# A change to a kernel

A Trainium2 kernel in raw Bass. Each change is traced through the code before it is run; then its result is given, and at the end why.

## The inputs

From the reference program:

~~~python
D_MODEL = 2048
BATCH = 1
SEQ = 256
DEPTH = 1
DEC_BATCH = 8
DEC_SEQ = 1
PAST_LEN = 2048
PAGE_SIZE = 128
HEAD_DIM = 128
N_HEADS = D_MODEL // HEAD_DIM
N_HEADS_SB = N_HEADS // 4
N_HEADS_MEM = 4
N_HEADS_DIL = N_HEADS - N_HEADS_SB - N_HEADS_MEM
W_DIL = N_HEADS_DIL * HEAD_DIM
W_SB = N_HEADS_SB * HEAD_DIM
W_MEM = N_HEADS_MEM * HEAD_DIM
PROJ_W = 3 * W_DIL + 3 * W_SB + W_MEM
DIL_PATTERNS = ((128, 1), (512, 4), (2048, 16))
WIN_MAX = max(w for w, _ in DIL_PATTERNS)
N_MEM = 256
D_FF = ((8 * D_MODEL // 3 + 255) // 256) * 256
ROPE_THETA = 10000.0
RMS_EPS = 1e-6
HALF_STEP = 0.5
Q_BLOCK = 128
ATTN_SCALE = HEAD_DIM ** -0.5
SB_BIAS_INIT = -6.0
POOL_NUM, POOL_DEN = 5, 4
kernel_name = 'hymba_dilated_stickbreak_memory_decoder_step'
~~~

The reference program's inputs, by name, type and shape:

~~~text
x_prompt: float32 [1, 256, 2048]
x_sample: float32 [8, 1, 2048]
mem_prompt: float32 [1, 256, 2048]
cache_win_k: float32 [1, 8, 2048, 8, 128]
cache_win_v: float32 [1, 8, 2048, 8, 128]
cache_sb_k: float32 [1, 160, 128, 4, 128]
cache_sb_v: float32 [1, 160, 128, 4, 128]
cache_mem_k: float32 [1, 8, 256, 4, 128]
cache_mem_v: float32 [1, 8, 256, 4, 128]
page_table: int32 [8, 16]
g_ffn1_pre: float32 [1, 2048]
w_ffn1_gu: float32 [1, 2048, 11264]
w_ffn1_down: float32 [1, 5632, 2048]
g_ffn1_post: float32 [1, 2048]
g_mix_pre: float32 [1, 2048]
w_in: float32 [1, 2048, 5120]
sb_bias: float32 [1, 4]
g_mem: float32 [1, 2048]
w_mem_kv: float32 [1, 2048, 1024]
g_out_a: float32 [1, 1024]
g_out_b: float32 [1, 512]
g_out_m: float32 [1, 512]
w_out: float32 [1, 2048, 2048]
g_mix_post: float32 [1, 2048]
g_ffn2_pre: float32 [1, 2048]
w_ffn2_gu: float32 [1, 2048, 11264]
w_ffn2_down: float32 [1, 5632, 2048]
g_ffn2_post: float32 [1, 2048]
~~~

## The kernel

This version passes the check below. Parts that the changes do not touch are left out, as marked.

~~~python
from contextlib import ExitStack
import numpy as np
import concourse.bass as bass
from concourse import mybir
F32 = mybir.dt.float32
F32R = mybir.dt.float32r
I32 = mybir.dt.int32
ACT = mybir.ActivationFunctionType
ALU = mybir.AluOpType
AX = mybir.AxisListType
P = 128
D_MODEL = 2048
SEQ = 256
DEC = 8
TOK = SEQ + DEC
KT = D_MODEL // P
D_FF = 5632
FF_STEPS = D_FF // 512
PAST = 2048
PAGE = 128
PAGES = PAST // PAGE
HD = 128
H_WIN, H_SB, H_MEM = 8, 4, 4
HEADS = H_WIN + H_SB + H_MEM
W_WIN, W_SB, W_MEM = H_WIN * HD, H_SB * HD, H_MEM * HD
N_MEM = 256
SCALE = HD ** -0.5
# ... lines 28 to 38 left out
G_MEM, G_PRE1, G_POST1, G_PREM, G_OUT, G_POSTM, G_PRE2, G_POST2 = range(0, 128, 16)
IN_GROUPS = [6, 7, 0, 1, 9, 2, 3, 4, 5, 8]
Q_GROUPS = {0: H_WIN, 2: 0, 3: 4, 4: H_WIN + H_SB}
KV_GROUPS = {1: 8, 5: 0, 6: 4, 7: 12, 8: 16, 9: 20}
# ... lines 43 to 45 left out
WIN_PARTS = [(1920, 1, 128), (0, 16, 96), (1536, 4, 96)]
TILES_B = PAGES // 2 + 3 + 1
# ... lines 48 to 54 stand in the diff
        return divmod(t, PAGES // 2)
# ... lines 56 to 70 stand in the diff
    first, last = TILES * i // (HEADS + 1), TILES * (i + 1) // (HEADS + 1)
    at = (first, first + 2, first + 4, last)
    return range(at[part], at[part + 1])
def decoder_step(nc, x_prompt, x_sample, mem_prompt, win_k, win_v, sb_k, sb_v, mem_k, mem_v, page_table,
                 gains, w_gu, w_down, w_in, sb_bias, w_mem_kv, w_out, consts, outs):
    (y_prompt, y_sample, nwk_p, nwv_p, nsk_p, nsv_p, nmk_p, nmv_p, nwk_s, nwv_s, nsk_s, nsv_s) = outs
    with ExitStack() as ctx:
        def sb(name, shape, dt=F32, where=ctx):
            return where.enter_context(nc.sbuf_tensor(name, shape, dt))
        def sem(name):
            return ctx.enter_context(nc.semaphore(name))
        raw = sb("raw", [P, RAW_SLOTS, 4, 512])
        wh = sb("wh", [P, UNIT_SLOTS, 2, 512], F32R)
        wl = sb("wl", [P, UNIT_SLOTS, 2, 512], F32R)
        with ExitStack() as part:
# ... lines 86 to 91 stand in the diff
        G = sb("G", [P, P])
        ident = sb("ident", [P, P])
        ones = sb("ones", [P, P])
# ... lines 95 to 97 left out
        win_count = sb("win_count", [P, 2, SEQ])
        sb_mask = sb("sb_mask", [P, 2, SEQ])
# ... lines 100 to 105 stand in the diff
        pages = sb("pages", [1, DEC * PAGES], I32)
        root = sb("root", [P, TOK])
        r_pre = sb("r_pre", [P, TOK])
        r_post = sb("r_post", [P, TOK])
        with ExitStack() as part:
            late_rows = sb("late_rows", [P, 2, 512], F32, part)
        sq = sb("sq", [P, 2, TOK])
        acc = sb("acc", [P, 3, TOK])
        with ExitStack() as part:
# ... lines 115 to 125 stand in the diff
        with ExitStack() as part:
            qT = sb("qT", [P, HEADS, TOK], F32, part)
        y = sb("y", [P, KT, TOK])
# ... lines 129 to 162 left out
        mem_sum = sb("mem_sum", [P, 2])
        mem_r = sb("mem_r", [P, 2])
        ps = [ctx.enter_context(nc.psum_tensor(f"ps{i}", [P, 512], F32)) for i in range(8)]
# ... lines 166 to 168 left out
        first_loaded, const_loaded, rows_loaded, mem_loaded = sem("first_loaded"), sem("const_loaded"), sem("rows_loaded"), sem("mem_loaded")
# ... lines 170 to 172 left out
        NORMS = ["ffn1", "post1", "mix", "out_a", "out_b", "out_m", "postm", "ffn2", "post2"]
        PREPS = ["mem", "ffn1", "mix", "out", "ffn2"]
        squared = {s: sem(f"squared_{s}") for s in NORMS}
# ... lines 176 to 182 stand in the diff
        g_read, silu_done, gate_ready, u_read, hh_made, hl_made, y_added = (
            [sem(f"{n}{l}") for l in range(2)]
            for n in ("g_read", "silu_done", "gate_ready", "u_read", "hh_made", "hl_made", "y_added"))
# ... lines 186 to 197 left out
        v_loaded = [sem(f"v_loaded{i}") for i in range(V_SLOTS)]
        x_parked, x_back, sample_sq = (sem(n) for n in ("x_parked", "x_back", "sample_sq"))
        UPDATES = ["mix", "ffn2", "end"]
        y_scaled = {s: sem(f"y_scaled_{s}") for s in UPDATES}
        sq_made = {s: sem(f"sq_made_{s}") for s in ("post1", "mix", "postm", "ffn2", "post2")}
        pages_summed = sem("pages_summed")
        k_used = sem("k_used")
        v_weighed, sum_taken, sum_picked = sem("v_weighed"), sem("sum_taken"), sem("sum_picked")
# ... lines 206 to 211 left out
        mem_stored, y_stored = sem("mem_stored"), sem("y_stored")
        rows_stored = [sem(f"rows_stored{i}") for i in range(4)]
        sample_out = sem("sample_out")
# ... lines 215 to 221 stand in the diff
        def unit_of(chunk):
            return 2 * chunk
        def raw_unit(c):
            chunk, n = divmod(c, 2)
            beside = CH_IN <= chunk < CH_IN + 8 or CH_OUT <= chunk < CH_OUT + 8
            return raw[:, chunk % RAW_SLOTS, n:4:2] if beside else raw[:, chunk % RAW_SLOTS, 2 * n:2 * n + 2]
# ... lines 228 to 233 stand in the diff
            return 4 * g + j if g < 2 else (4 * (g - 2) + j) % 6
        def is_sb(h):
            return H_WIN <= h < H_WIN + H_SB
        def per_head(ap, n):
            return ap.rearrange("p (b h) -> p b h", h=n)
        def halves(ap):
# ... lines 240 to 254 stand in the diff
            def load_const(tile, src):
                sp.dma_start(tile, src).then_inc(const_loaded, 16)
            def load_chunk(n, slot, src, first=False):
                if not first:
                    sp.wait_ge(lo_made, 2 * n - 6)
                sp.dma_start(raw[:, slot], src).then_inc(w_loaded[slot], 16)
            def load_pair(n, c, weights, cols, first=False):
                if not first:
                    sp.wait_ge(lo_made, 2 * n - 6)
                src = weights.rearrange("(k p) (g n) -> p g k n", p=P, n=512)[:, cols, 2 * c:2 * c + 2]
                sp.dma_start(raw[:, n % RAW_SLOTS].rearrange("p (g k) n -> p g k n", g=2), src
                             ).then_inc(w_loaded[n % RAW_SLOTS], 16)
            def load_neighbours(n, c, weights, col):
                sp.wait_ge(lo_made, 2 * n - 6)
                src = weights.rearrange("(k p) n -> p k n", p=P)[:, 2 * c:2 * c + 2, 512 * col:512 * col + 1024]
                sp.dma_start(raw[:, n % RAW_SLOTS].rearrange("p (k g) n -> p k (g n)", g=2), src
                             ).then_inc(w_loaded[n % RAW_SLOTS], 16)
            for tile, src in ((gain_rows, gains), (ident, consts["ident"]), (ones, consts["ones"])):
                sp.dma_start(tile[:], src).then_inc(first_loaded, 16)
            for t in range(2):
                sp.dma_start(x_rows[:, t], x_prompt[0, P * t:P * t + P]).then_inc(rows_loaded, 16)
            sp.dma_start(xs_rows[:], x_sample[:, 0]).then_inc(rows_loaded, 16)
# ... lines 277 to 283 left out
            load_const(tri[:], consts["tri"])
            load_const(cosT[:], consts["cos"])
            load_const(sinT[:], consts["sin"])
            load_const(win_count[:], consts["win_count"])
# ... lines 288 to 293 stand in the diff
                wgu = w_gu[l][0].rearrange("(k p) n -> p k n", p=P)
                wdn = w_down[l][0].rearrange("(k p) n -> p k n", p=P)
                def gate_up(i, n):
                    for half in range(2):
# ... lines 298 to 317 left out
            def load_in(n):
# ... lines 319 to 325 left out
                if n < 40:
                    src, col = win_, IN_GROUPS[g]
                else:
                    src, col = wout, g - 10
                load_chunk(CH_IN + n, c, src[:, 4 * c:4 * c + 4, 512 * col:512 * col + 512])
            def load_tile(b, k, dst, done, pool, window, memory):
                if k < PAGES // 2:
                    for j in range(2):
                        page = sp.value_load(pages[0:1, bass.ds(b * PAGES + (2 * k + j), 1)])
                        sp.dma_start(dst[:, 512 * j:512 * j + 512],
                                     pool[0][bass.ds(page, 1)].rearrange("a p h d -> p (a h d)")
                                     ).then_inc(done, 16)
                elif k < TILES_B - 1:
                    at, step, n = WIN_PARTS[k - PAGES // 2]
                    src = window[0][bass.ds(b, 1)][:, at:at + step * (n - 1) + 1:step]
                    sp.dma_start(dst[0:n], src.rearrange("a p h d -> p (a h d)")).then_inc(done, 32)
                else:
                    src = memory[0][bass.ds(b, 1)].rearrange("a (t p) h d -> p (a t) (h d)", p=P)
                    sp.dma_start(dst.rearrange("p (t n) -> p t n", t=2), src).then_inc(done, 32)
            def load_keys(t):
                b, k = key_tile(t)
                if t >= K_SLOTS:
                    sp.wait_ge(k_used, t - K_SLOTS + 1)
# ... lines 349 to 355 stand in the diff
            sp.wait_ge(squared["mix"], KT)
            sp.wait_ge(xl_ready["mix"], KT)
            sp.dma_start(x_park, xT[:].rearrange("p k t -> p (k t)")).then_inc(x_parked, 16)
            for n in range(10, 12):
                load_in(n)
            sp.wait_ge(x_parked, 16)
# ... lines 362 to 369 left out
            for t in range(t, TILES):
# ... lines 371 to 394 stand in the diff
                pe.wait_ge(lo_made, v + 1)
                for j in range(4):
                    if first and guard is not None:
                        guard(j)
                    out = ps[bank[j] if isinstance(bank, list) else bank + j][:, 0:width]
                    for kk in range(2):
# ... lines 401 to 404 left out
                        mm = pe.matmul(out, w_lo, rh(k0 + kk), start=False, stop=last and kk == 1)
                    if last and j < 3:
                        mm.then_inc(done, 1)
                mm.then_inc(unit_used, 1)
# ... lines 409 to 430 left out
            def sum_partitions(name, bank, a=0, width=TOK):
                pe.wait_ge(squared[name], {"out_a": H_WIN, "out_b": H_SB, "out_m": H_MEM}.get(name, KT))
                pe.matmul(ps[bank][:, 0:width], ones[:], acc[:, a, 0:width], start=True, stop=True
                          ).then_inc(summed, 1)
# ... lines 435 to 453 left out
            def ffn(l, base, name, guard_g, guard_u, bank_free):
# ... lines 455 to 467 left out
                def down(i, par, v, end=False):
                    def guard(q, j):
                        if q >= 2:
                            pe.wait_ge(y_added[l], i * 16 + (16 + 4 * (q - 2) + j + 1))
                        elif end:
                            pe.wait_ge(y_added[l], i * 16 + (8 + 4 * q + j + 1))
# ... lines 474 to 484 left out
                for pair in range(0, (FF_STEPS - 1) // 2):
                    i = pair * 2 + 1
                    for a in range(2):
                        v = i * 24 + (u0 - 8 + 24 * a)
# ... lines 489 to 497 stand in the diff
            ffn(0, CH_FFN1, "ffn1", lambda j: None, lambda j: None, lambda: pe.wait_ge(turn_read, KT))
            u_mem = unit_of(CH_MEM)
            def value_unit(c):
                v, slot = u_mem + 2 * c + 1, (2 * c + 1) % UNIT_SLOTS
                pe.wait_ge(lo_made, v + 1)
                for t in range(2):
                    if c == 0:
                        pe.wait_ge(y_added[0], 16 * FF_STEPS + 12 + t + 1)
                    out = ps[4 + t][:]
                    for kk in range(2):
# ... lines 508 to 511 left out
                        mm = pe.matmul(out, x_lo, wh[:, slot, kk], start=False, stop=c == 7 and kk == 1)
                    if c == 7 and t == 0:
                        mm.then_inc(memv_done, 1)
                mm.then_inc(unit_used, 1)
# ... lines 516 to 523 left out
            def turn_memory_keys():
                pe.wait_ge(rooted, nth("post1"))
                pe.wait_ge(memk_read, 4)
                for t in range(2):
                    for h in range(H_MEM):
                        mm = pe.transpose(ps[6 + t][:, P * h:P * h + P], memkT[:, h, P * t:P * t + P], ident[:])
# ... lines 530 to 613 left out
            def turn(i):
# ... lines 615 to 618 left out
                if H_WIN <= h < H_WIN + H_SB:
# ... lines 620 to 622 left out
                    mm = pe.matmul(out[:, SEQ:512], tri[:], spent[:, SEQ:512], start=True, stop=True)
                else:
                    for kt in range(2):
                        for qt in range(2):
                            mm = pe.transpose(ps[bank][:, SEQ * kt + P * qt:SEQ * kt + P * qt + P],
                                              sm[:, i % 2, qt, P * kt:P * kt + P], ident[:])
                mm.then_inc(c_made, 1)
            def weigh(i):
# ... lines 631 to 634 left out
                for kt in range(2):
# ... lines 636 to 640 left out
                    mm = pe.matmul(ps[4][:, 0:SEQ], val, pT[:, i % 2, kt], start=kt == 0, stop=kt == 1)
                mm.then_inc(o_done, 1)
            pe.wait_ge(kv_rows_made, 18)
            score(0)
            score(1)
            def weigh_values(t):
# ... lines 647 to 656 stand in the diff
                    elif k < MEM_TILE:
                        pe.wait_ge(p_ready, 3)
                        c = k - PAGES // 2
                        q, first, last = j, c == 0, c == 2
                        by = zw[0:n, 2 * c + j].rearrange("p b h -> p (b h)")
# ... lines 662 to 668 stand in the diff
                for h in range(HEADS):
                    kind = 0 if is_sb(h) else 1 + h // 4 if h < H_WIN else 3
                    at = HD * (h % 4)
                    mm = pe.matmul(ps[7][:, DEC * h:DEC * h + DEC], sums[:, 0 if is_sb(h) else 1, at:at + HD],
                                   pick[:, kind, h % 4:4 * DEC:4], start=True, stop=True)
                mm.then_inc(sum_picked, 1)
# ... lines 675 to 698 left out
            two_groups(u_out, TOK, (4, 0), (out_done, out_done),
                       (lambda j: wait_one(j, o_read, HEADS), lambda j: wait_one(j, rooted, nth("out_m"))),
                       xl_ready["out"], lambda: None)
            for g in range(2, 4):
                group(u_out + 8 * g, TOK, 4 * ((g + 1) % 2), out_done,
                      lambda j: pe.wait_ge(out_read, 4 * (g - 2) + j + 1))
# ... lines 705 to 724 stand in the diff
                if isinstance(i, int):
                    c, i = i * per + c, 0
# ... lines 727 to 735 left out
            def upper(name, k, ready, n, gain):
                act.wait_ge(ready, n)
                src = qT if name == "out" else mem_space if name == "mem" else xT
                width = N_MEM if name == "mem" else TOK
                scale = 1.0 if gain is None else G[:, gain + k:gain + k + 1]
                act.activation(xh[:, k, 0:width], src[:, k, 0:width], ACT.Copy, scale=scale
                               ).then_inc(xh_ready[name], 1)
            def take_root(name, bank, size, before, half=False, width=TOK):
                act.wait_ge(summed, nth(name))
                if before is not None:
                    act.wait_ge(r_ready, nth(before))
                f = 4.0 if half else 1.0
                act.activation(root[:, 0:width], ps[bank][:, 0:width], ACT.Sqrt, scale=f / size,
                               bias=eps[:, 1:2] if half else eps[:, 0:1]).then_inc(rooted, 1)
            def root_beside(name, before):
                act.wait_ge(summed, nth(name))
                if before is not None:
                    act.wait_ge(r_ready, nth(before))
                act.activation(root[:, 0:512 - TOK], ps[0][:, TOK:512], ACT.Sqrt, scale=1.0 / D_MODEL, bias=eps[:, 0:1])
                act.activation(root[:, 512 - TOK:TOK], ps[1][:, TOK:2 * TOK + TOK - 512], ACT.Sqrt,
                               scale=1.0 / D_MODEL, bias=eps[:, 0:1]).then_inc(rooted, 1)
# ... lines 757 to 765 stand in the diff
                        square(name, k, xT)
            act.wait_ge(eps_ready, 2)
            act.activation(mem_r[:], eps[:], ACT.Copy)
# ... lines 769 to 775 left out
            def square_memory(t):
# ... lines 777 to 779 left out
                act.activation(mem_square[:], mem_space[:, :, P * t:P * t + P], ACT.Square,
                               accum_out=mem_sum[:, t:t + 1]).then_inc(mem_squared, 1)
# ... lines 782 to 799 left out
            def ffn(l, base, name, ready, ready_n, gain, before):
# ... lines 801 to 824 left out
                for pair in range(0, (FF_STEPS - 1) // 2):
                    i = pair * 2 + 1
                    for a in range(2):
# ... lines 828 to 838 left out
                        for c in range(16, 24):
                            split(at + c, i)
# ... lines 841 to 846 stand in the diff
                    if l == 0:
                        memory_upper(4 + q)
                    if q >= 1:
                        for k in range(4 * q - 4, 4 * q):
# ... lines 851 to 858 stand in the diff
                if c < 8:
                    act.wait_ge(unit_used, u_mem + 2 * c + 2)
                    upper_pair("mix", c, x_ready["mix"], 0, G_PREM)
# ... lines 862 to 868 left out
            for c in range(8):
                split(u_in + 2 * c + AHEAD)
                if c == 0:
                    for t in range(2):
                        act.wait_ge(memk_turned, t + 1)
                        act.activation(mem_out[:, t], ps[6 + t][:], ACT.Copy).then_inc(mem_rows_made, 1)
# ... lines 875 to 987 left out
            for i, (name, n) in enumerate((("out_a", W_WIN), ("out_b", W_SB), ("out_m", W_MEM))):
                act.wait_ge(summed, nth(name))
                act.wait_ge(banks_open, 1)
                act.activation(r_heads[i][:], ps[i][:, 0:TOK], ACT.Sqrt, scale=1.0 / n, bias=eps[:, 0:1]
                               ).then_inc(rooted, 1)
# ... lines 993 to 1001 left out
            for g in range(2, 4):
                for c in range(8):
                    split(u_out + 8 * g + c + AHEAD)
                    for k in ([c] if g == 2 else [8 + c // 2] if c % 2 == 1 else []):
                        square("postm", k, y, out_read, k + 1)
            for k in range(12, 16):
# ... lines 1008 to 1015 stand in the diff
            def step(ins):
                nonlocal steps
                ins.then_inc(dve_step, 1)
                steps += 1
            def settle():
                dve.wait_ge(dve_step, steps)
# ... lines 1022 to 1029 left out
            def lower(name, k, gain):
                dve.wait_ge(xh_ready[name], k + 1)
                src = qT if name == "out" else mem_space if name == "mem" else xT
# ... lines 1033 to 1041 left out
            def invert(name, dst, width=TOK):
                dve.wait_ge(rooted, nth(name))
                dve.reciprocal(dst[:, 0:width], root[:, 0:width]).then_inc(r_ready, 1)
# ... lines 1045 to 1061 left out
            def update_pair(name, c, gain):
                if c < 8:
                    for k in (2 * c, 2 * c + 1):
                        dve.scalar_tensor_tensor(out=y[:, k], in0=y[:, k], scalar=G[:, gain + k:gain + k + 1],
                                                 in1=r_post[:], op0=ALU.mult, op1=ALU.mult
                                                 ).then_inc(y_scaled[name], 1)
            def ffn(l, base, name, gain, post_gain, then, bring_in=None):
# ... lines 1069 to 1135 left out
                v = u0 - 8 + 24 * FF_STEPS
                for q in range(4):
                    split(v + 2 * q + AHEAD)
                    split(v + 2 * q + 1 + AHEAD)
# ... lines 1140 to 1148 stand in the diff
                split(u_mem + 2 * c + AHEAD)
                if c == 3:
                    update_pair("mix", 0, G_POST1)
                    update_pair("mix", 1, G_POST1)
# ... lines 1153 to 1157 left out
                if c == 2:
                    invert("post1", r_post)
                    dve.wait_ge(r_ready, nth("post1"))
# ... lines 1161 to 1194 left out
            def add_turned(n, half):
# ... lines 1196 to 1200 left out
                dve.tensor_tensor(part, part, swap[:, 2 * half:2 * half + 2], ALU.add).then_inc(roped, 1)
            def take_scores(t):
# ... lines 1203 to 1207 left out
                for j in range(2):
                    for h in range(4):
# ... lines 1210 to 1216 left out
                        ins = dve.tensor_tensor_reduce(at, ps[bank][0:n, HD * h:HD * h + HD], at, 1.0, 0.0,
                                                       ALU.mult, ALU.add, z)
                ins.then_inc(k_used, 1)
            step(dve.memset(zw[:], FAR))
# ... lines 1221 to 1227 stand in the diff
            for t in range(SB_TILES):
                take_scores(t)
# ... lines 1230 to 1237 left out
            dve.tensor_tensor(per_head(small[:, 0, 0:64], H_WIN), heads_first(qT[:, 0:H_WIN, SEQ:TOK]),
                              heads_first(kv[:, 0:H_WIN, SEQ:TOK]), ALU.mult).then_inc(new_prod, 1)
# ... lines 1240 to 1345 left out
            def mask_weights(i):
                dve.wait_ge(s_weight, 2 + i - H_WIN)
                out = pT[:, i % 2].rearrange("p t q -> p (t q)")
                dve.tensor_tensor(out, out, sb_mask[:].rearrange("p t s -> p (t s)"), ALU.mult
                                  ).then_inc(pt_made, 1)
            def take_sums(t):
# ... lines 1352 to 1359 stand in the diff
                        dve.scalar_tensor_tensor(out=total, in0=part, scalar=chosen[:, b:b + 1], in1=total,
                                                 op0=ALU.mult, op1=ALU.add).then_inc(sum_taken, 1)
            step(dve.tensor_reduce(chosen[:], pick[:, 0].rearrange("p (b h) -> p b h", h=4), AX.X, ALU.add))
            settle()
# ... lines 1364 to 1403 left out
            def normed(c):
# ... lines 1405 to 1409 left out
                if c < 8:
                    for h in (2 * c, 2 * c + 1):
                        r = r_heads[0 if h < H_WIN else 1 if h < H_WIN + H_SB else 2]
                        dve.scalar_tensor_tensor(out=qT[:, h], in0=qT[:, h],
                                                 scalar=G[:, G_OUT + h:G_OUT + h + 1], in1=r[:],
                                                 op0=ALU.mult, op1=ALU.mult).then_inc(x_ready["out"], 1)
# ... lines 1416 to 1433 left out
                    dve.tensor_copy(y[:, 4 * g + j], ps[4 * ((g + 1) % 2) + j][:, 0:TOK]).then_inc(out_read, 1)
# ... lines 1435 to 1444 stand in the diff
            def settled(ins):
# ... lines 1446 to 1449 left out
            def squares(name, src, tiles, ready, a=0, width=TOK, before=None):
                if before is not None:
                    pool.wait_ge(summed, nth(before))
                for n, k in enumerate(tiles):
                    ready(k)
                    x = src[:, k, 0:width]
                    if n == 0:
                        pool.tensor_tensor(acc[:, a, 0:width], x, x, ALU.mult).then_inc(squared[name], 1)
                        continue
                    settled(pool.tensor_tensor(sq[:, k % 2, 0:width], x, x, ALU.mult))
                    pool.wait_ge(squared[name], n)
                    pool.tensor_tensor(acc[:, a, 0:width], acc[:, a, 0:width], sq[:, k % 2, 0:width], ALU.add
                                       ).then_inc(squared[name], 1)
                pool.wait_ge(squared[name], len(tiles))
            def add_square(name, k, before):
                if k == 0:
                    pool.wait_ge(summed, nth(before))
# ... lines 1467 to 1472 left out
            def update(name, before=None):
                for k in range(KT + 4):
                    if k < KT:
                        pool.wait_ge(y_scaled[name], k + 1)
                        pool.tensor_tensor(xT[:, k], xT[:, k], y[:, k], ALU.add).then_inc(x_ready[name], 1)
                    if before is not None and k % 2 == 1 and k >= 5:
                        add_square(name, k - 5, before)
                        add_square(name, k - 4, before)
# ... lines 1481 to 1527 left out
            for r in range(18):
# ... lines 1529 to 1531 left out
                if t < 2:
                    dst = dst_p[0, 0, P * t:P * t + P, col:col + 4].rearrange("s h d -> s (h d)")
                else:
                    dst = dst_s[0, :, 0, col:col + 4].rearrange("s h d -> s (h d)")
# ... lines 1536 to 1548 left out
            for k in range(KT):
                add_square("postm", k, "out_m")
            pool.wait_ge(x_back, 16)
# ... lines 1552 to 1560 stand in the diff
    f = np.float32
    p = np.arange(P)
    inv_freq = np.power(f(10000.0), -np.arange(HD // 2, dtype=f) / f(HD // 2))
    pos = np.concatenate([np.arange(SEQ), np.full(DEC, PAST)]).astype(f)
    ang = (inv_freq[:, None] * pos[None, :]).astype(f)
# ... lines 1566 to 1570 left out
    before = (s.T < q.T).astype(f)
    parts = np.zeros((P, 3), f)
    for c, (at, step, n) in enumerate(WIN_PARTS):
# ... lines 1574 to 1576 left out
    for kind, quadrants in enumerate(((0, 1, 2, 3), (0,), (1,), (2, 3))):
        for at in quadrants:
            picks[32 * at:32 * at + 32, kind] = np.eye(32, dtype=f)
    return {
        "ident": np.eye(P, dtype=f),
        "ones": np.ones((P, P), f),
        "tri": (p[:, None] > p[None, :]).astype(f),
        "cos": np.concatenate([cos, cos]),
        "sin": np.concatenate([sin, -sin]),
        "win_count": np.ascontiguousarray(count.reshape(2, P, SEQ).transpose(1, 0, 2).astype(f)),
# ... lines 1587 to 1592 stand in the diff
           g_mix_pre, w_in, sb_bias, g_mem, w_mem_kv, g_out_a, g_out_b, g_out_m, w_out, g_mix_post,
# ... lines 1594 to 1603 left out
        return nc.dram_tensor(name, a.shape, _mybir.dt.from_np(a.dtype), kind="ExternalInput").ap()
# ... lines 1605 to 1624 left out
~~~

## The check

Each version is built for the chip and then run in the instruction-level simulator with its race detector on. The run must end, and the outputs must be finite and agree with the reference within bounds. A version can fail by a data race, a semaphore race, a deadlock, NaN or inf, wrong values, a read of memory that it has not written, or a refusal by the build. The simulator fills memory that was never written with NaN and refuses most reads of bytes that still belong to an earlier tile. The race detector takes semaphore waits and drains, with what follows from them, as order. Queue order serves between TensorE's matmuls and transposes, except in the row-tile case below; on another engine it does not order a compute instruction's write after an earlier compute instruction's read, whatever the distance. It also counts as data races, when nothing orders them, two engines on one PSUM bank and 32-partition quadrant, reads included; two matmuls from different row tiles of one tiling mode into one bank and quadrant; and two Pool instructions in which different Q7 cores both read or both write the same 16 partitions, the cores being counted from each operand's start partition. A wait on an engine's compute instruction covers its earlier compute instructions. Most reads of SBUF or PSUM bytes last written under another tensor's name are refused, padding included.

## Change 1, to the kernel above

~~~diff
--- before.py
+++ after.py
@@ -48,7 +48,7 @@
 SB_TILES = DEC * PAGES // 2
 MEM_TILE = TILES_B - 1
 K_SLOTS = 6
-V_SLOTS = 7
+V_SLOTS = 10
 TILES = DEC * TILES_B
 def key_tile(t):
     if t < SB_TILES:
@@ -56,15 +56,18 @@
     t -= SB_TILES
     return (t, MEM_TILE) if t < DEC else ((t - DEC) // 3, PAGES // 2 + (t - DEC) % 3)
 def value_tile(t):
-    if t < SB_TILES:
-        return divmod(t, PAGES // 2)
-    b, k = divmod(t - SB_TILES, 4)
-    return b, PAGES // 2 + k
+    if t < PAGES // 2:
+        return 0, t
+    b, r = divmod(t - PAGES // 2, 12)
+    if b == DEC - 1:
+        return b, PAGES // 2 + r
+    return (b + 1, r // 3 * 2 + r % 3) if r % 3 < 2 else (b, PAGES // 2 + r // 3)
 def tile_rows(k):
     return WIN_PARTS[k - PAGES // 2][2] if PAGES // 2 <= k < MEM_TILE else P
+SUM_ORDER = [(0, 0)] + [(kind, b + 1 - kind) for b in range(DEC - 1) for kind in range(2)] + [(1, DEC - 1)]
 def sum_of(t):
     b, k = value_tile(t)
-    return b if k < PAGES // 2 else DEC + b
+    return SUM_ORDER.index((int(k >= PAGES // 2), b))
 def sums_ended(t):
     return [sum_of(t)] if t >= 0 and value_tile(t)[1] in (PAGES // 2 - 1, MEM_TILE) else []
 def share(i, part):
@@ -86,6 +89,7 @@
             k_cache = sb("k_cache", [P, K_SLOTS - 2, 1024], F32, part)
         with ExitStack() as part:
             sums = sb("sums", [P, 2, 512], F32, part)
+            late_values = sb("late_values", [P, 3, 1024], F32, part)
         xT = sb("xT", [P, KT, TOK])
         memkT = sb("memkT", [P, H_MEM, N_MEM])
         memv = sb("memv", [P, 2, W_MEM])
@@ -100,6 +104,7 @@
         part_count = sb("part_count", [P, 3])
         pick = sb("pick", [P, 4, DEC * 4])
         chosen = sb("chosen", [P, DEC])
+        owner = sb("owner", [P, DEC])
         eps = sb("eps", [P, 2])
         r_out = sb("r_out", [P, TOK])
         bias = sb("bias", [P, H_SB])
@@ -115,11 +120,17 @@
             xh = sb("xh", [P, KT, TOK], F32R, part)
             xl = sb("xl", [P, KT, TOK], F32R, part)
         with ExitStack() as part:
-            v_cache = sb("v_cache", [P, V_SLOTS, 1024], F32, part)
+            v_cache = sb("v_cache", [P, V_SLOTS - 3, 1024], F32, part)
             rows = sb("rows", [P, 2, 512], F32, part)
         with ExitStack() as part:
             out_rows = sb("out_rows", [P, 2, D_MODEL], F32, part)
-            out_rows_s = sb("out_rows_s", [DEC, D_MODEL], F32, part)
+            sample_rows = sb("sample_rows", [P, P], F32, part)
+            old_sample = sb("old_sample", [P, P], F32, part)
+            new_sample = sb("new_sample", [P, P], F32, part)
+            last_sq = sb("last_sq", [P, 4, TOK], F32, part)
+            end_root = sb("end_root", [P, 2 + DEC], F32, part)
+            end_r = sb("end_r", [P, 2 + DEC], F32, part)
+            sample_r = sb("sample_r", [P, 1 + DEC], F32, part)
         xh_space = sb("xh_space", [P, 2 * KT * TOK])
         with ExitStack() as part:
             x_rows = sb("x_rows", [P, 2, D_MODEL], F32, part)
@@ -176,7 +187,7 @@
         summed = sem("summed")
         rooted = sem("rooted")
         r_ready = sem("r_ready")
-        x_ready = {s: sem(f"x_ready_{s}") for s in ("mix", "out", "ffn2", "end")}
+        x_ready = {s: sem(f"x_ready_{s}") for s in ("mix", "out", "ffn2")}
         xh_ready = {s: sem(f"xh_ready_{s}") for s in PREPS}
         xl_ready = {s: sem(f"xl_ready_{s}") for s in PREPS}
         g_done, u_done, d_done = ([sem(f"{n}_done{l}") for l in range(2)] for n in "gud")
@@ -215,7 +226,8 @@
         scored, s_free, a_made, e_made, p_made, b_done, c_made, pt_made, o_done, o_read = (
             sem(n) for n in ("scored", "s_free", "a_made", "e_made", "p_made", "b_done", "c_made", "pt_made",
                              "o_done", "o_read"))
-        y_turned, y_rows_made = sem("y_turned"), [sem(f"y_rows_made{i}") for i in range(2)]
+        rows_turned, sample_gathered = sem("rows_turned"), sem("sample_gathered")
+        rows_taken_act, rows_taken_dve = sem("rows_taken_act"), sem("rows_taken_dve")
         r_heads = (r_pre, r_post, r_out)
         def nth(name):
             return NORMS.index(name) + 1
@@ -228,6 +240,9 @@
         def key_slot(t):
             s = t % K_SLOTS
             return head_space[:, 1024 * s:1024 * s + 1024] if s < 2 else k_cache[:, s - 2]
+        def value_slot(t):
+            s = t % V_SLOTS
+            return v_cache[:, s] if s < V_SLOTS - 3 else late_values[:, s - V_SLOTS + 3]
         def row_slot(n):
             return rows[:, n] if n < 2 else late_rows[:, n - 2]
         def block_bank(g, j):
@@ -240,15 +255,9 @@
             return ap.rearrange("p (b a h) -> p a b h", a=2, h=4)
         def heads_first(ap):
             return ap.rearrange("p h b -> p b h")
-        def take_rows(eng, r):
-            t, q = r % 3, r // 3
-            dst = out_rows[:, t] if t < 2 else out_rows_s
-            dst, src = dst[:, 512 * q:512 * q + 512], ps[r % 8][0:P if t < 2 else DEC, :]
-            eng.wait_ge(y_turned, r + 1)
-            if r % 2 == 0:
-                eng.activation(dst, src, ACT.Copy).then_inc(y_rows_made[0], 1)
-            else:
-                eng.tensor_copy(dst, src).then_inc(y_rows_made[1], 1)
+        PIECES = [(t, q) for t in range(2) for q in range(4)]
+        def row_piece(t, q):
+            return out_rows[:, t, 512 * q:512 * q + 512]
         block = ctx.enter_context(nc.Block())
         @block.sync
         def _(sp):
@@ -288,6 +297,7 @@
             load_const(sb_mask[:], consts["sb_mask"])
             load_const(part_count[:], consts["part_count"])
             load_const(pick[:], consts["pick"])
+            load_const(owner[:], consts["owner"])
             load_const(bias[:], sb_bias.to_broadcast([P, H_SB]))
             load_const(pages[:], page_table.rearrange("b p -> (b p)").rearrange("(a n) -> a n", a=1))
             def ffn(l, base):
@@ -349,7 +359,7 @@
                 load_tile(b, k, key_slot(t), k_loaded[t % K_SLOTS], sb_k, win_k, mem_k)
             for n in range(10):
                 load_in(n)
-            sp.wait_ge(const_loaded, 16 * 9)
+            sp.wait_ge(const_loaded, 16 * 10)
             sp.wait_ge(xl_ready["mem"], KT)
             for t in range(2):
                 load_keys(t)
@@ -371,24 +381,23 @@
                 load_keys(t)
             sp.wait_ge(unit_used, unit_of(CH_IN + 40))
             for t in range(TILES):
+                if t == V_SLOTS - 3:
+                    sp.wait_ge(k_used, TILES)
                 if t >= V_SLOTS:
                     sp.wait_ge(v_weighed, t - V_SLOTS + 1)
-                load_tile(*value_tile(t), v_cache[:, t % V_SLOTS], v_loaded[t % V_SLOTS], sb_v, win_v, mem_v)
+                load_tile(*value_tile(t), value_slot(t), v_loaded[t % V_SLOTS], sb_v, win_v, mem_v)
             sp.wait_ge(v_weighed, TILES)
             sp.wait_ge(sum_picked, 1)
             sp.dma_start(xT[:].rearrange("p k t -> p (k t)"), x_park).then_inc(x_back, 16)
             for n in range(44, 56):
                 load_in(n)
             ffn(1, CH_FFN2)
-            for r in range(12):
-                t, q = r % 3, r // 3
-                sp.wait_ge(y_rows_made[r % 2], r // 2 + 1)
-                if t < 2:
-                    dst, src = y_prompt[0, P * t:P * t + P, 512 * q:512 * q + 512], out_rows[:, t]
-                else:
-                    dst, src = y_sample[:, 0, 512 * q:512 * q + 512], out_rows_s
-                sp.dma_start(dst, src[:, 512 * q:512 * q + 512]).then_inc(y_stored, 16)
-            sp.wait_ge(y_stored, 16 * 12)
+            for n, (t, q) in enumerate(PIECES):
+                sp.wait_ge(rows_taken_dve, 4 + n + 1)
+                sp.dma_start(y_prompt[0, P * t:P * t + P, 512 * q:512 * q + 512], row_piece(t, q)).then_inc(y_stored, 16)
+            sp.wait_ge(rows_taken_dve, 4 + 8 + 1)
+            sp.dma_start(y_sample[:, 0].rearrange("b (k p) -> (b k) p", p=P), sample_rows[:]).then_inc(y_stored, 16)
+            sp.wait_ge(y_stored, 16 * 9)
         @block.tensor
         def _(pe):
             def unit(v, slot, rh, rl, k0, bank, width, first, last, done=None, guard=None):
@@ -489,9 +498,6 @@
                         gate_up(i + a, v)
                         down(i + (a - 1), a % 2, v + 16)
                 down(FF_STEPS - 1, (FF_STEPS - 1) % 2, u0 - 8 + 24 * FF_STEPS, end=True)
-                if l == 1:
-                    pe.wait_ge(y_added[l], 16 + 16 * FF_STEPS)
-                    sum_partitions("post2", 0)
             def wait_one(j, s, n):
                 if j == 0:
                     pe.wait_ge(s, n)
@@ -647,10 +653,10 @@
                 b, k = value_tile(t)
                 n, number = tile_rows(k), sum_of(t)
                 pe.wait_ge(v_loaded[t % V_SLOTS], 32 * (t // V_SLOTS + 1))
-                if k in (0, PAGES // 2) and number >= 2:
-                    pe.wait_ge(sum_taken, number - 1)
+                if k in (0, PAGES // 2) and number >= 3:
+                    pe.wait_ge(sum_taken, number - 2)
                 for j in range(2):
-                    values = v_cache[0:n, t % V_SLOTS, 512 * j:512 * j + 512]
+                    values = value_slot(t)[0:n, 512 * j:512 * j + 512]
                     if k < PAGES // 2:
                         q, first, last = (2 * k + j) % 4, k < 2, k >= PAGES // 2 - 2
                         by = zsb[:, 2 * k + j].rearrange("p b h -> p (b h)")
@@ -662,7 +668,7 @@
                     else:
                         q, first, last = 2 + j, True, True
                         by = zm[:, j].rearrange("p b h -> p (b h)")
-                    mm = pe.matmul(ps[5 + number % 2][32 * q:32 * q + 32, :], by, values, start=first, stop=last)
+                    mm = pe.matmul(ps[5 + number % 3][32 * q:32 * q + 32, :], by, values, start=first, stop=last)
                 mm.then_inc(v_weighed, 1)
             def pick_sums():
                 pe.wait_ge(sum_taken, 2 * DEC)
@@ -705,20 +711,43 @@
             pe.wait_ge(out_read, 16)
             sum_partitions("postm", 0)
             ffn(1, CH_FFN2, "ffn2", lambda j: wait_one(j, rooted, nth("postm")), lambda j: None, lambda: None)
-            pe.wait_ge(rooted, nth("post2"))
-            for r in range(12):
-                t, q = r % 3, r // 3
-                if t == 0:
-                    pe.wait_ge(x_ready["end"], 4 * q + 4)
-                if r >= 8:
-                    pe.wait_ge(y_rows_made[r % 2], (r - 8) // 2 + 1)
-                for k in range(4):
-                    src = xT[:, 4 * q + k]
-                    if t < 2:
-                        mm = pe.transpose(ps[r % 8][:, P * k:P * k + P], src[:, P * t:P * t + P], ident[:])
-                    else:
-                        mm = pe.transpose(ps[r % 8][0:DEC, P * k:P * k + P], src[:, SEQ:TOK], ident[:])
-                mm.then_inc(y_turned, 1)
+            def turn_rows(i):
+                t, q = PIECES[i % 8]
+                source = xT if i < 8 else y
+                if i >= 8:
+                    pe.wait_ge(y_scaled["end"], 4 * q + 4)
+                if 7 <= i < 11 or i >= 15:
+                    pe.wait_ge(rows_taken_dve, i - 6 if i < 11 else i - 10)
+                elif i >= 11:
+                    pe.wait_ge(rows_taken_act, i - 10)
+                for k in range(4 * q, 4 * q + 4):
+                    mm = pe.transpose(ps[i % 7][:, P * (k % 4):P * (k % 4) + P], source[:, k, P * t:P * t + P], ident[:])
+                mm.then_inc(rows_turned, 1)
+            def sum_tokens(square, first, last):
+                for n, tokens in enumerate((square[:, 0:P], square[:, P:SEQ])):
+                    pe.matmul(ps[7][:, n:n + 1], tokens, ones[:, 0:1], start=first and n == 0, stop=last,
+                              skip_group_check=True)
+                return pe.matmul(ps[7][:, 2:2 + DEC], ones[:], square[:, SEQ:TOK], start=False, stop=last,
+                                 skip_group_check=True)
+            pe.wait_ge(y_added[1], 16 * FF_STEPS + 12)
+            for i in range(4):
+                turn_rows(i)
+            pe.wait_ge(y_added[1], 16 + 16 * FF_STEPS)
+            pe.wait_ge(squared["post2"], KT - 4)
+            sum_tokens(acc[:, 0], True, False)
+            for n in range(4):
+                pe.wait_ge(sq_made["post2"], KT - 4 + n + 1)
+                mm = sum_tokens(last_sq[:, n], False, n == 3)
+                if n < 3:
+                    turn_rows(4 + n)
+            mm.then_inc(summed, 1)
+            for i in range(7, 16):
+                turn_rows(i)
+            pe.wait_ge(rows_taken_dve, 6)
+            pe.wait_ge(sample_gathered, 1)
+            pe.transpose(ps[2][:, 0:P], old_sample[:], ident[:]).then_inc(rows_turned, 1)
+            pe.wait_ge(sample_gathered, 2)
+            pe.transpose(ps[2][:, P:2 * P], new_sample[:], ident[:]).then_inc(rows_turned, 1)
         @block.scalar
         def _(act):
             def split(c, i=0, per=24):
@@ -757,9 +786,15 @@
             def square(name, k, src, ready=None, n=0):
                 if ready is not None:
                     act.wait_ge(ready, n)
-                if k >= 2:
+                last = name == "post2" and k >= KT - 4
+                if k >= 2 and not last:
                     act.wait_ge(squared[name], k - 1)
-                act.activation(sq[:, k % 2], src[:, k], ACT.Square).then_inc(sq_made[name], 1)
+                act.activation(last_sq[:, k - KT + 4] if last else sq[:, k % 2], src[:, k], ACT.Square
+                               ).then_inc(sq_made[name], 1)
+                if name == "post2":
+                    act.wait_ge(sq_made[name], k + 1)
+                    act.activation(y[:, k], y[:, k], ACT.Copy, scale=G[:, G_POST2 + k:G_POST2 + k + 1]
+                                   ).then_inc(y_scaled["end"], 1)
             def squares_behind(name, c):
                 if c >= 1:
                     for k in (2 * c - 2, 2 * c - 1):
@@ -841,6 +876,8 @@
                             if l == 0 and i + a == FF_STEPS - 1 and c % 2 == 1:
                                 memory_upper((c - 16) // 2)
                 post = ("post1", "post2")[l]
+                if l == 1:
+                    act.activation(mem_sum[:, 0:1], eps[:, 0:1], ACT.Sqrt)
                 for q in range(4):
                     for c in range(2):
                         split(u0 - 8 + 24 * FF_STEPS + 2 * q + c + AHEAD)
@@ -851,8 +888,15 @@
                             square(post, k, y, y_added[l], 16 * FF_STEPS + k + 1)
                 for k in range(12, 16):
                     square(post, k, y, y_added[l], 16 * FF_STEPS + k + 1)
-                if l == 1:
-                    take_root("post2", 0, D_MODEL, name, half=True)
+            def end_rows():
+                act.wait_ge(summed, nth("post2"))
+                act.activation(end_root[:], ps[7][:, 0:2 + DEC], ACT.Sqrt, scale=4.0 / D_MODEL, bias=eps[:, 1:2]
+                               ).then_inc(rooted, 1)
+                for i in range(4, 8):
+                    act.wait_ge(rows_turned, i + 1)
+                    act.activation(row_piece(*PIECES[i]), ps[i % 7][:], ACT.Copy).then_inc(rows_taken_act, 1)
+                act.wait_ge(rows_turned, 17)
+                act.activation(sample_rows[:], ps[2][:, 0:P], ACT.Copy).then_inc(rows_taken_act, 1)
             ffn(0, CH_FFN1, "ffn1", turn_read, 0, G_PRE1, None)
             u_mem, u_in = unit_of(CH_MEM), unit_of(CH_IN)
             def mix_upper(c):
@@ -1008,8 +1052,7 @@
                 square("postm", k, y, out_read, k + 1)
             take_root("postm", 0, D_MODEL, "out_m")
             ffn(1, CH_FFN2, "ffn2", x_ready["ffn2"], 0, G_PRE2, "postm")
-            for r in range(0, 12, 2):
-                take_rows(act, r)
+            end_rows()
         @block.vector
         def _(dve):
             steps = 0
@@ -1140,9 +1183,6 @@
                     take_down(FF_STEPS - 1, q, v)
                     if l == 0:
                         lower_pair("mem", 4 + q, G_MEM)
-                if l == 1:
-                    invert(then, r_post)
-                    dve.wait_ge(r_ready, nth(then))
             ffn(0, CH_FFN1, "ffn1", G_PRE1, G_POST1, "post1")
             u_mem, u_in = unit_of(CH_MEM), unit_of(CH_IN)
             for c in range(8):
@@ -1221,7 +1261,7 @@
             settle()
             take_projection(0)
             take_projection(1)
-            dve.wait_ge(const_loaded, 16 * 9)
+            dve.wait_ge(const_loaded, 16 * 10)
             step(dve.tensor_tensor(cosT[:], cosT[:], r_pre[:], ALU.mult))
             step(dve.tensor_tensor(sinT[:], sinT[:], r_pre[:], ALU.mult))
             settle()
@@ -1352,8 +1392,8 @@
                 for number in sums_ended(t):
                     dve.wait_ge(v_weighed, t + 1)
                     dve.wait_ge(sum_taken, number)
-                    kind, b = divmod(number, DEC)
-                    total, part = sums[:, kind], ps[5 + number % 2][:]
+                    kind, b = SUM_ORDER[number]
+                    total, part = sums[:, kind], ps[5 + number % 3][:]
                     if b == 0:
                         dve.tensor_scalar(total, part, chosen[:, b:b + 1], None, ALU.mult).then_inc(sum_taken, 1)
                     else:
@@ -1435,10 +1475,34 @@
             invert("postm", r_post)
             dve.wait_ge(r_ready, nth("postm"))
             ffn(1, CH_FFN2, "ffn2", G_PRE2, G_POST2, "post2", lambda c: update_pair("ffn2", c, G_POSTM))
-            for c in range(8):
-                update_pair("end", c, G_POST2)
-            for r in range(1, 12, 2):
-                take_rows(dve, r)
+            def gather_sample(dst, source):
+                dve.tensor_copy(dst[:].rearrange("p (b k) -> p k b", b=DEC), source[:, :, SEQ:TOK]
+                                ).then_inc(sample_gathered, 1)
+            gather_sample(old_sample, xT)
+            for i in range(4):
+                dve.wait_ge(rows_turned, i + 1)
+                dve.tensor_copy(row_piece(*PIECES[i]), ps[i % 7][:]).then_inc(rows_taken_dve, 1)
+            dve.wait_ge(rooted, nth("post2"))
+            dve.reciprocal(end_r[:], end_root[:]).then_inc(r_ready, 1)
+            dve.wait_ge(y_scaled["end"], KT)
+            gather_sample(new_sample, y)
+            dve.wait_ge(r_ready, nth("post2"))
+            step(dve.tensor_tensor_reduce(sample_r[:, 1:1 + DEC], end_r[:, 2:2 + DEC], owner[:], 1.0, 0.0, ALU.mult,
+                                          ALU.add, sample_r[:, 0:1]))
+            for i in range(8, 16):
+                t, q = PIECES[i - 8]
+                dve.wait_ge(rows_turned, i + 1)
+                if t == 0:
+                    dve.wait_ge(rows_taken_dve, q + 1)
+                else:
+                    dve.wait_ge(rows_taken_act, q + 1)
+                dve.scalar_tensor_tensor(out=row_piece(t, q), in0=ps[i % 7][:], scalar=end_r[:, t:t + 1],
+                                         in1=row_piece(t, q), op0=ALU.mult, op1=ALU.add).then_inc(rows_taken_dve, 1)
+            settle()
+            dve.wait_ge(rows_turned, 18)
+            dve.wait_ge(rows_taken_act, 5)
+            dve.scalar_tensor_tensor(out=sample_rows[:], in0=ps[2][:, P:2 * P], scalar=sample_r[:, 0:1], in1=sample_rows[:],
+                                     op0=ALU.mult, op1=ALU.add).then_inc(rows_taken_dve, 1)
         @block.gpsimd
         def _(pool):
             steps = 0
@@ -1552,9 +1616,8 @@
             update("ffn2", "postm")
             pool.memset(y[:], 0.0).then_inc(y_added[1], 16)
             ffn(1)
-            for k in range(KT):
+            for k in range(KT - 4):
                 add_square("post2", k, "ffn2")
-            update("end")
             pool.wait_ge(mem_stored, 16 * 4)
             pool.wait_ge(stored, 16 * 6)
 def shape_constants():
@@ -1587,6 +1650,7 @@
         "sb_mask": np.ascontiguousarray(before.reshape(2, P, SEQ).transpose(1, 0, 2)),
         "part_count": parts,
         "pick": picks,
+        "owner": (p[:, None] // KT == np.arange(DEC)[None, :]).astype(f),
     }
 def kernel(x_prompt, x_sample, mem_prompt, cache_win_k, cache_win_v, cache_sb_k, cache_sb_v,
            cache_mem_k, cache_mem_v, page_table, g_ffn1_pre, w_ffn1_gu, w_ffn1_down, g_ffn1_post,
~~~

### Trace

1. Hunks in order.
- Constants: `V_SLOTS` 7→10; `value_tile` reordered; `SUM_ORDER` added; `sum_of` now indexes it.
- SBUF: `late_values` [P,3,1024] beside `sums`; `owner`; `v_cache` stays at 7 slots; the output region drops `out_rows_s` and gains seven small tiles.
- Semaphores: `x_ready["end"]`, `y_turned` and two `y_rows_made` go; `rows_turned`, `sample_gathered`, `rows_taken_act`, `rows_taken_dve` and three `v_loaded` come.
- SP: one more constant (count 9→10); value loads through `value_slot` with a `k_used` wait at t=7; nine output DMAs.
- PE: sums rotate over banks 5, 6, 7; the `post2` sum is replaced by `sum_tokens` into `ps[7]`; 16 `turn_rows` plus two sample transposes into `ps[2]`.
- ACT: `square` for post2 uses `last_sq` and scales `y` in place; a Sqrt into `mem_sum`; `end_rows`.
- DVE: the `invert` in ffn and `update_pair("end")` go; sample gathers, piece copies and fused adds come.
- Pool: 12 post2 squares instead of 16; `update("end")` goes. Host: `owner`.

2. Does `value_tile` cover every tile once? t=0..7 gives (0,0..7). t=8,9,10 gives (1,0),(1,1),(0,8). t=18 gives (1,7), t=19 gives (0,11). t=91 is (6,11); t=92..95 is (7,8..11). That is 8+84+4 = 96 = `TILES`. Sums end as (0,0),(0,1),(1,0),(0,2),… , which is `SUM_ORDER`, length 16.

3. Is a sum bank reused too early? Sum n shares its bank with n−3, and `pe.wait_ge(sum_taken, number - 2)` means sums 0..n−3 were taken. Sums 1 and 2 are open together in banks 6 and 7, so `start` in one does not clear the other. Who used bank 7 before t=10, and when `p_ready` reaches 3, stand in left-out lines; neither is guessed at.

4. Is `late_values` free when loaded? `sums` is 4 KiB and `late_values` 12 KiB, 16 KiB together, the size of `k_cache`; `xT` is 16,896 bytes, and its contents are parked. At t=7 `sp.wait_ge(k_used, TILES)` precedes the first load into slot 7. The restore of `xT` waits for `v_weighed` = 96 and `sum_picked`. Slot t%10 with wait `32 * (t // V_SLOTS + 1)` matches 32 per load, and window rows are read as `[0:n]`, just what was loaded.

5. Constants: tri, cos, sin, win_count, sb_mask, part_count, pick, owner, bias and pages make ten, and both printed waits say `16 * 10`.

6. Output region: 16,384 + 3·512 + 4,224 + 116 bytes is about 22 KiB, under the 33,792 of `xh` and `xl`. The first writes there are after waits on `y_added` counts of the last step or on DVE's take of its down products, which PE issues after its last use of xh and xl.

7. In-place scaling of `y`: ACT waits `y_added` at 16·11+k+1, squares, waits `sq_made` k+1, then writes. PE waits `y_scaled["end"]` at 4q+4; DVE waits 16. `last_sq` has one buffer per k, and PE waits `sq_made` 13..16. The `mem_sum` write follows earlier ACT work that later waits have covered.

8. `sum_tokens`: start clears `ps[7]`'s bits on all four quadrants once, then columns 1 and 2..9 overwrite because their bits are clear, and later calls add; this is the rule the Trainium skill gives under PSUM. Bank 7 is free after `y_added` = 192.

9. `turn_rows` banks. i=0..3 use banks 0..3 after `y_added` = 188; the guards tie `ps[4+t]` to the last quarter, so 0..3 are free. i=7 (bank 0) waits dve 1; i=10 (bank 3) waits dve 4; i=11 (bank 4) waits act 1; i=14 (bank 0, held by i=7, ACT's fourth copy) waits act 4; i=15 (bank 1, held by i=8, DVE's fifth) waits dve 5. The counts all fit, and no wait cycle appears: ACT's root needs only `summed`, which PE raises before i=7.

10. Sample part. PE waits dve 6, so i=9's content of bank 2 has been read. Then it issues `pe.transpose(ps[2][:, 0:P], old_sample[:], ident[:]).then_inc(rows_turned, 1)`, raising the count to 17; then `pe.wait_ge(sample_gathered, 2)`; then `pe.transpose(ps[2][:, P:2 * P], new_sample[:], ...)`, count 18.
ACT does `act.wait_ge(rows_turned, 17)` and reads `ps[2][:, 0:P]`.
Is ACT's read ordered against the second transpose? ACT waits for 17, not 18. PE's only wait between the two is on `sample_gathered`, which DVE raised to 2 before its piece i=8, hence before dve 6. So that wait is already met, and it says nothing about ACT. PE never waits for `rows_taken_act` 5.

11. The bytes differ (columns 0..127 against 128..255) but both lie in the one 2 KiB bank, on all 128 partitions. The Trainium skill's PSUM page says a TensorE write and a ScalarE read in one bank and quadrant collide even at disjoint columns. The check counts this as a data race.

12. DVE's last read waits `rows_turned` 18 and `rows_taken_act` 5, so it is clear of both. SP's last wait on `rows_taken_dve`, 13, equals 4+8+1. `owner` (p//16) agrees with the "(b k)" rows, so the values would be right.

13. Weighing: the bank 2 overlap is certain from printed lines, since no path orders ACT's read either way with transpose 18. Nothing printed leads to an earlier hang, bad value or refusal; the left-out bank 7 history could add a fault, likely of the same kind. The forecast is a data race between ACT's copy of `ps[2][:, 0:P]` and PE's transpose of `new_sample`.

Verdict before the run: it fails with a data race (chance of passing: 6 in 100).

### Result

The version failed with a data race.

~~~text
PsumBankConflict: PSUM bank conflict (core 0): Activation READ(ps2) and the earlier PE WRITE(ps2) both use PSUM bank 2, partitions 0-31, and nothing orders them: the earlier instruction is PE instruction #16369 and engine Activation is only synchronized with PE instructions through #16368.
Prior Instruction I-20998 :  PE Matmult wait:S[sample_gathered]>=2 out=[dt.float32@ps2_set+128:[[512, 128], [1, 128]]] in=[dt.float32@ident_set:[[128, 128], [1, 128]], dt.float32@new_sample_set:[[128, 128], [1, 128]]] start_tensor_calc=True stop_tensor_calc=True is_transpose=True tile_size=(128, 128) tile_position=(0, 0)  update:S[rows_turned]++1
Current Instruction I-23703 : ACT Activation wait:S[rows_turned]>=17 out=[dt.float32@sample_rows_set:[[128, 128], [1, 128]]] in=[dt.float32@ps2_set:[[512, 128], [1, 128]], 0, 1, 0] func=ActivationFunctionType.Copy  update:S[rows_taken_act]++1
~~~

## Trying a fix

Steps 10 and 11 found it: PE #16369 is the `new_sample` transpose into `ps[2]`, raising `rows_turned` to 18, while ACT's read waits only for 17, hence #16368. A repair can order read and write; waiting for 18 does, and no bank or semaphore is added.

~~~diff
--- before.py
+++ after.py
@@ -896,5 +896,5 @@
                     act.wait_ge(rows_turned, i + 1)
                     act.activation(row_piece(*PIECES[i]), ps[i % 7][:], ACT.Copy).then_inc(rows_taken_act, 1)
-                act.wait_ge(rows_turned, 17)
+                act.wait_ge(rows_turned, 18)
                 act.activation(sample_rows[:], ps[2][:, 0:P], ACT.Copy).then_inc(rows_taken_act, 1)
             ffn(0, CH_FFN1, "ffn1", turn_read, 0, G_PRE1, None)
~~~

At 18 both transposes have finished, so ACT has bank 2 alone; DVE's read still waits for `rows_taken_act` 5. No cycle arises: the second transpose needs `sample_gathered` 2 and `rows_taken_dve` 6, neither of which depends on ACT's fifth copy. PE issues nothing into `ps[2]` afterwards, and space and counts stay the same. The remaining risk is a fault that the first one hid, in bank 7's left-out history or in the reused space. Chance of passing: 86 in 100.

The patched version passed the check.

The pass confirms that waiting for 18 removes the conflict and that the raised count brings no deadlock; the patched version was not run on a chip. It cures the fault. ACT's fifth copy can no longer start before the `new_sample` transpose has finished. Alternatively, PE could wait for `rows_taken_act` 5 before that transpose; that version was not run. Bank 7's earlier users remain in left-out lines, as the forecast allowed.

## Why change 1 failed

The deciding rule, in the check and on the Trainium skill's PSUM page, goes by bank and quadrant, not by address. Before the change each of the twelve row outputs had a bank to itself, read after `eng.wait_ge(y_turned, r + 1)`, and from `r >= 8` PE waited for `y_rows_made` before reuse. On a chip, that page measured a collision error and wrong read data even at disjoint columns; whether these two would overlap in time is not run.

The trace in hindsight. Steps 10 and 11 decided it, and they hold. The recount agrees: 8+84+4 = 96 tiles, sixteen sums, ten constants, 16·11+16 = 192, and 4+8+1 = 13. Steps 3, 6 and 7 leaned partly on left-out lines: bank 7's earlier users, PE's last use of `xh` and `xl`, and the readers of `mem_sum`. The failing run does not settle these by itself. The patched version keeps that code and passes, which settles them for the simulator only. The run showed no second fault.

To carry over. When a change puts a second PE output into a PSUM bank that another engine starts reading after the first, check that the reader waits for the last write, or that PE waits for the read; disjoint columns of one bank and quadrant give no protection.
